# A change to a kernel

A Trainium2 kernel in raw Bass. Each change is traced through the code before it is run; then its result is given, and at the end why.

## The inputs

From the reference program:

~~~python
D_MODEL = 1024
BATCH = 1
SEQ = 512
DEPTH = 1
HG_HEADS = 8
HG_DK = 128
HG_DV = D_MODEL // HG_HEADS
HG_CHUNK = 64
RET_HEADS = 8
RET_DV = D_MODEL // RET_HEADS
RET_DK = RET_DV // 2
RET_CHUNK = 128
ROPE_BASE = 10000.0
EPS = 1e-6
HG_Q = HG_HEADS * HG_DK
HG_V = HG_HEADS * HG_DV
RET_Q = RET_HEADS * RET_DK
RET_V = RET_HEADS * RET_DV
SPLITS = [HG_Q, HG_Q, HG_V, HG_V, RET_Q, RET_Q, RET_V, RET_V, D_MODEL, D_MODEL]
D_IN = sum(SPLITS)
DEPTH_2 = 2
N_A_LAYERS = DEPTH_2 // 2
N_B_LAYERS = DEPTH_2 - N_A_LAYERS
CONV_WIDTH = 31
HEAD_DIM = 64
N_HEADS = D_MODEL // HEAD_DIM
N_KV_HEADS = N_HEADS // 4
GROUP = N_HEADS // N_KV_HEADS
WINDOW = 128
BLOCK = 128
N_BUCKETS = 32
MAX_DISTANCE = 128
D_FF = -(-8 * D_MODEL // (3 * 256)) * 256
NEG_INF = -1e30
_drawn_inputs = setup_inputs
def setup_inputs(seed=0):
    out = dict(first_inputs(seed))
    for name, value in second_inputs(seed + 1).items():
        if name != "x":
            out[name + "_2"] = value
    return out
def setup_inputs(seed=0):
    import zlib
    import numpy as np
    out = dict(_drawn_inputs(seed))
    spreads = {}
    factors = {'norm_g': 3.268,
     'b_ada': 3.12,
     'hg_lb_logits': 7.003,
     'hg_norm_g': 8.0,
     'ret_norm_g': 8.0,
     'conv_b_pw1_2': 3.627,
     'conv_ln_b_2': 3.868,
     'norm_kv_2': 4.274,
     'sinks_2': 8.0}
    for name, (base, spread) in spreads.items():
        noise = np.random.default_rng([zlib.crc32(name.encode()), seed]).standard_normal(out[name].shape)
        drawn = base * np.exp(spread * noise) if base else spread * noise
        out[name] = __import__('jax').numpy.asarray(drawn.astype(out[name].dtype))
    for name, factor in factors.items():
        out[name] = (out[name] * factor).astype(out[name].dtype)
    return out
~~~

## The kernel

This version passes the check below. Parts that the changes do not touch are left out, as marked.

~~~python
from contextlib import ExitStack
import numpy as np
import concourse.bass as bass
from concourse import mybir
F32 = mybir.dt.float32
F32R = mybir.dt.float32r
I32 = mybir.dt.int32
ACT = mybir.ActivationFunctionType
ALU = mybir.AluOpType
AX_X = mybir.AxisListType.X
P = 128
T = 512
D = 1024
KC = D // P
NT = T // P
SLOTS = 4
# ... lines 17 to 25 left out
FF_CHUNKS = 22
FF_PARTS = (8, 8, 6)
HALF = KC // 2
TH = T // 2
PAIRED = tuple(c + h * HALF for c in range(HALF) for h in range(2))
# ... lines 31 to 37 left out
DVE_CHUNKS = (0, 2, 3, 4)
# ... lines 39 to 49 left out
def tap_schedule():
    stop = {c: {SHARED_CHUNK: SHARED_AT, PART_CHUNK: PART_AT}.get(c, TAPS) for c in DVE_CHUNKS}
    done, bank, last, order, runs, n = {c: 0 for c in DVE_CHUNKS}, {}, {}, [], [], 0
# ... lines 53 to 74 left out
GROUP = P // FOLD
# ... lines 76 to 85 left out
    for layer in range(2):
        if layer == 1:
            sizes += [("kv", 4), ("q", KC), ("w_o", KC)]
        for part, n in enumerate(FF_PARTS):
            sizes += [(f"up{layer}{part}", 2 * n), (f"down{layer}{part}", KC)]
    at, starts = 0, {}
# ... lines 92 to 96 left out
START, QUADS = phase_starts()
# ... lines 98 to 111 left out
class Steps:
    def __init__(self, eng, sem):
        self.eng, self.sem = eng, sem
        self.base, self.local, self.i, self.per = 0, 0, None, 0
    def enter(self, i, per):
        self.base, self.local, self.i, self.per = self.base + self.local, 0, i, per
    def leave(self, trips):
        assert self.local == self.per, (self.local, self.per)
        self.base, self.local, self.i, self.per = self.base + trips * self.per, 0, None, 0
    def mark(self, ins):
        ins.then_inc(self.sem, 1)
        self.local += 1
        return self.local
    def wait(self, local=None):
        v = self.base + (self.local if local is None else local)
        self.eng.wait_ge(self.sem, v if self.i is None else self.i * self.per + v)
    def done(self, ins):
        self.mark(ins)
        self.wait()
def program(nc, weights, ada_in, c_in, xT, x_turned, vec_in, sinks_in, rel_in, ret_tab, lvl_in, eye_in, tri_in, hot_in, ident_in, taps_in,
            rel_scratch, glu_scratch, outT):
    ctx = ExitStack()
    with ctx:
        def sb(name, shape, dt=F32, where=ctx):
            return where.enter_context(nc.sbuf_tensor(name, shape, dt))
        def sem(name):
            return ctx.enter_context(nc.semaphore(name))
# ... lines 139 to 154 left out
        ones = ones_r[:].bitcast(F32)
# ... lines 156 to 160 left out
        sq = sb("sq", [P, 2, T])
        lnv = sb("lnv", [P, T])
        rstd = sb("rstd", [P, T])
        hbuf = sb("hbuf", [P, 4, T])
        sink = sb("sink", [P, AH])
        sink_neg = sb("sink_neg", [P, AH])
        first = ExitStack()
# ... lines 168 to 200 left out
        second = ExitStack()
# ... lines 202 to 207 left out
        res = sb("res", [P, KC, T], where=second)
# ... lines 209 to 214 left out
        early_mem = ExitStack()
        hot = sb("hot", [33, REACH + 1], where=early_mem)
        rel = sb("rel", [33, AH], where=early_mem)
        rel_rows = sb("rel_rows", [AH, REACH + 1], where=early_mem)
        early_mem.close()
        spread_part = sb("spread_part", [P, FOLD, SPREAD], where=conv_mem)
# ... lines 221 to 230 stand in the diff
        vtok = sb("vtok", [P, NT, KVH * HD], where=attn_mem)
        qT = sb("qT", [P, 2, T], where=attn_mem)
        scores = sb("scores", [P, 2, NT, BAND], where=attn_mem)
# ... lines 234 to 239 left out
        attn_mem.close()
# ... lines 241 to 244 left out
        gps = ctx.enter_context(nc.psum_tensor("gps", [P, SLOTS, T], F32))
        aps = ctx.enter_context(nc.psum_tensor("aps", [P, 4, T], F32))
# ... lines 247 to 251 left out
        evicted = [sem(f"evicted{j}") for j in range(SLOTS)]
# ... lines 253 to 267 left out
        made = sem("made")
# ... lines 269 to 273 left out
        sq_ready = sem("sq_ready")
        sq_used = sem("sq_used")
# ... lines 276 to 308 left out
        res_ready = sem("res_ready")
# ... lines 310 to 333 left out
        sum_made = sem("sum_made")
        sum_high = sem("sum_high")
        sum_low = sem("sum_low")
        diff_made = sem("diff_made")
        diff_high = sem("diff_high")
        diff_low = sem("diff_low")
        first_low = sem("first_low")
# ... lines 341 to 346 stand in the diff
        silu_ready = sem("silu_ready")
        ff_ready = sem("ff_ready")
        ff_hi = sem("ff_hi")
# ... lines 350 to 352 left out
        def vcol(name, c=0):
            return vec[:, VEC[name] + c:VEC[name] + c + 1]
# ... lines 355 to 367 left out
        def close(ap, level):
            return ap.rearrange("p (n e h) -> p n e h", e=2, h=(P >> level) // 2)
# ... lines 370 to 375 left out
        products = [hbuf[:, 0, :], hbuf[:, 1, :], hbuf[:, 2, :], sq[:, 0, :], sq[:, 1, :]]
# ... lines 377 to 379 left out
        RMS_MIX, RMS_FIRST, RMS_LN, RMS_FF0, RMS_ATTN, RMS_FF1, RMS_LAST = range(7)
        SUMS = {}
        USED = {}
        for n in range(7):
            SUMS[n] = SUMS.get(n - 1, 0) + (KC if n in (RMS_MIX, RMS_LN) else 1)
            USED[n] = USED.get(n - 1, 0) + (KC - 2 if n - 1 in (RMS_FIRST, RMS_FF0, RMS_ATTN, RMS_FF1) else 0)
# ... lines 386 to 393 stand in the diff
            a, b = w[:, 2 * s, :], w[:, 2 * s + 1, :]
            made = {} if sums is None else {f"sum{n}": sums[:, s, at, :] for at, n in enumerate((1, 2, 4))}
            return {"w11": a[:, 0:T], "w12": a[:, T:], "diff": b[:, 0:T], "w22": b[:, T:], **made}
        def ff_parts(layer):
            for part, n in enumerate(FF_PARTS):
                yield part, n, layer * FF_CHUNKS + sum(FF_PARTS[:part]), START[f"up{layer}{part}"], START[f"down{layer}{part}"]
# ... lines 400 to 470 left out
        def _(pool):
# ... lines 472 to 522 left out
            TT(total, conv[:, DVE_CHUNKS[0], :], conv[:, POOL_CHUNK, :], ALU.add).then_inc(conv_sum, 1)
# ... lines 524 to 531 left out
            def pair_low(I, f, s):
                raw, hi, lo = blocks_of(w_raw, s), blocks_of(w_hi, s, sum_hi), blocks_of(w_lo, s, sum_lo)
                pool.wait_ge(hi_ready[2 * s], I + 1)
                TT(lo["w11"], raw["w11"], hi["w11"].bitcast(F32), ALU.subtract).then_inc(first_low, 1)
                pool.wait_ge(raw_in[2 * s + 1], I * 16 + 16)
                pool.wait_ge(diff_low, f + 1)
                TT(diff[:], raw["w11"], raw["diff"], ALU.subtract).then_inc(diff_made, 1)
                TT(lo["w12"], raw["w12"], hi["w12"].bitcast(F32), ALU.subtract).then_inc(lo_ready[2 * s], 1)
                pool.wait_ge(diff_high, f + 1)
# ... lines 541 to 549 stand in the diff
            lows(START["pw2"] + 1, START["up00"])
            ffn(0)
            lows(START["kv"], START["up10"])
            ffn(1)
        @block.scalar
        def _(act):
            own = Steps(act, act_own)
            def w_high(I, j):
                act.wait_ge(raw_in[j], I * 16 + 16)
                act.wait_ge(tile_done[j], I + 1)
                nc.scalar.copy(w_hi[:, j, :], w_raw[:, j, :]).then_inc(hi_ready[j], 1)
            def ahead(I, j):
                if not isinstance(I, int) or I * SLOTS + j + 3 < QUADS * SLOTS:
                    w_high(I + (j + 3) // SLOTS, (j + 3) % SLOTS)
# ... lines 564 to 568 left out
            def rms_square(n, c, src):
                if c >= 2:
                    act.wait_ge(sum_done, SUMS[n] - KC + c - 1)
                nc.scalar.activation(sq[:, c % 2, :], src, ACT.Square).then_inc(sq_ready, 1)
            def rms_finish(n, out=rstd, bank=aps[:, 0, :]):
                act.wait_ge(sum_done, SUMS[n])
                own.done(nc.scalar.activation(lnv[:], bank, ACT.Ln, bias=eps_col[:], scale=1.0 / D))
                nc.scalar.activation(out[:], lnv[:], ACT.Exp, scale=-0.5).then_inc(rstd_ready, 1)
            def gain_high(dst, c, gain):
                nc.scalar.mul(dst[:, c, :], res[:, c, :], gain(c)).then_inc(xh_ready, 1)
# ... lines 579 to 605 left out
            with act.Fori(0, PAIRS) as p:
                def at(c):
                    return p * (PAIR_CHUNKS // SLOTS) + (START["pairs"] + c // SLOTS)
                def chunk(c):
                    ahead(at(c), c % SLOTS)
                    return full(at(c), c % SLOTS)
                def bank(u):
# ... lines 613 to 719 left out
            def residual(phase, n, gain=None, dst=None, double=None, first_ahead=0):
                tables()
                for c in range(KC):
# ... lines 723 to 729 left out
                    square = nc.scalar.activation(sq[:, c % 2, :], res[:, c, :], ACT.Square)
                    if double is not None:
                        square = nc.scalar.activation(hbuf[:, c % 2, :], res[:, c, :], ACT.Square, scale=double(c))
# ... lines 733 to 745 left out
            def tap_products(first, last):
                for i in range(max(first, 0), max(last, 0)):
                    c, k = POOL_TAPS[i]
                    src, w = glu[:, c, k:k + T], vcol("w_dw", c + k * KC)
# ... lines 750 to 758 left out
            for c in range(KC):
# ... lines 760 to 765 left out
                nc.scalar.activation(conv[:, c, :], conv[:, c, :], ACT.Sigmoid, bias=vcol("b_pw1", c + KC)).then_inc(sig_ready, 1)
                tap_products(4 * c + 8 - 2 * POOL_TAPS_FROM, 4 * c + 10 - 2 * POOL_TAPS_FROM)
            for j in range(SLOTS):
                act.wait_ge(evicted[j], START["pw2"] + 1)
# ... lines 770 to 779 left out
            nc.scalar.mul(small[:, 0, :], aps[:, 1, 0:P], -1.0 / D).then_inc(mean_small, 1)
# ... lines 781 to 786 left out
            nc.scalar.activation(small[:, 2, :], small[:, 1, :], ACT.Exp, scale=-0.5).then_inc(rstd_small, 1)
            for c in range(KC):
                act.wait_ge(h_ready, KC + c + 1)
                nc.scalar.activation(xa_hi[:, c, :], hbuf[:, c % 4, :], ACT.Silu, bias=vcol("ln_b", c)).then_inc(xh_ready, 1)
                nc.scalar.activation(conv[:, c, :], hbuf[:, c % 4, :], ACT.Silu, bias=vcol("ln_b", c)).then_inc(silu_done, 1)
            raw, high = [blocks_of(w_raw, s) for s in range(2)], [blocks_of(w_hi, s, sum_hi) for s in range(2)]
            def first_row_high(I, s):
                act.wait_ge(raw_in[2 * s], I * 16 + 16)
                act.wait_ge(tile_done[2 * s], I + 1)
                nc.scalar.copy(w_hi[:, 2 * s, :], w_raw[:, 2 * s, :]).then_inc(hi_ready[2 * s], 1)
            def last_block_high(I, s):
                act.wait_ge(raw_in[2 * s + 1], I * 16 + 16)
                act.wait_ge(tile_done[2 * s + 1], I + 1)
                nc.scalar.copy(high[s]["w22"], raw[s]["w22"]).then_inc(hi_ready[2 * s + 1], 1)
# ... lines 801 to 810 stand in the diff
                nc.scalar.copy(high[s]["diff"], diff[:]).then_inc(diff_high, 1)
            def pair_high(I, f, s, back=1):
                first_row_high(I, s)
                sums_high(I, f, s, back)
# ... lines 815 to 851 stand in the diff
                    act.wait_ge(evicted[s], I + 2)
                    nc.scalar.activation(sq[:, s, :], sq[:, s, :], ACT.Silu).then_inc(silu_ready, 1)
# ... lines 854 to 862 stand in the diff
                        I1, s1 = up + (k + 1) // 2, (k + 1) % 2
                        more = k + 1 < n
                        if more:
                            first_row_high(I1, s1)
                        else:
# ... lines 868 to 875 stand in the diff
                        if k > 0:
                            hidden_high(f - 1, k - 1, 1 - s)
                        copied(f, 3, hbuf[:, 2 * s + 1, 0:TH], UP_ROW[s])
                        if more:
                            last_block_high(I1, s1)
                            diff_to_high(I1, f + 1, s1)
                        else:
                            w_high(down, 1)
                        copied(f, 4, GATE_ROW[s][:, TH:], UP_ROW[s])
# ... lines 885 to 915 left out
            for t in range(NT):
                ins = nc.scalar.mul(vtok[:, t, :], gps[:, 2 + t // 2, (t % 2) * 2 * P:(t % 2 + 1) * 2 * P], r_col[:, 1, t:t + 1])
# ... lines 918 to 952 left out
        def _(dve):
            own = Steps(dve, dve_own)
            TT, TS, STT = nc.vector.tensor_tensor, nc.vector.tensor_scalar, nc.vector.scalar_tensor_tensor
# ... lines 956 to 1035 left out
            with dve.Fori(0, PAIRS) as p:
# ... lines 1037 to 1039 left out
                def chunk(c):
# ... lines 1041 to 1043 left out
                def bank(u):
# ... lines 1045 to 1139 left out
                def branch_column(e):
                    c = GATE_CHUNKS[e]
                    dve.wait_ge(raw_in[c % SLOTS], at(c) * 16 + 16)
                    own.done(nc.vector.tensor_tensor_reduce(
                        hbuf[:, 2:4, :].rearrange("p e t -> p (e t)"), w_raw[:, c % SLOTS, :], silu_c, op0=ALU.mult, op1=ALU.add,
                        scale=1.0, scalar=0.0, accum_out=gate_sum[:, e:e + 1]))
# ... lines 1146 to 1177 left out
                def mix(e):
                    out = mixed[:, bass.ds(p * 2 + e, 1), :].rearrange("p o (a n s) -> p o a n s", n=2, s=P)
                    a, b = (gates[:, 2 * r + e:2 * r + e + 1, :] for r in range(2))
                    TT(out[:, :, :, 0, :], *(g[:, :, 0:2 * P].rearrange("p o (a s) -> p o a s", a=2) for g in (a, b)), ALU.add)
                    back = [[T, 1], [P, 2], [-1, P]]
                    TT(out[:, :, :, 1, :], view(a, 3 * P - 1, back), view(b, 3 * P - 1, back), ALU.add).then_inc(mixed_ready, 1)
# ... lines 1184 to 1221 left out
            def residual(phase, n, scale=None, shift=None, build=None, double=False):
                def add_squares(m):
                    dve.wait_ge(sq_ready, KC * n + m + 1)
                    if m > 1:
                        dve.wait_ge(sq_used, USED[n] + m - 1)
                    ins = TT(lnv[:], sq[:, 0, :] if m == 1 else lnv[:], sq[:, m % 2, :], ALU.add)
                    if double:
                        total = hbuf[:, 2, :]
                        ins = TT(total, hbuf[:, 0, :] if m == 1 else total, hbuf[:, m % 2, :], ALU.add)
                    ins.then_inc(sq_used, 1)
# ... lines 1232 to 1236 left out
                for c in range(KC):
# ... lines 1238 to 1241 left out
                    if scale is not None:
                        ins = STT(res[:, c, :], b, scale(c), res[:, c, :], ALU.mult, ALU.add)
                    elif shift is not None:
                        ins = STT(res[:, c, :], b, shift(c), res[:, c, :], ALU.add, ALU.add)
                    else:
                        ins = TT(res[:, c, :], b, res[:, c, :], ALU.add)
# ... lines 1248 to 1265 left out
            def taps(plan):
                for c, k, b, last in plan:
                    src, w, bank = glu[:, c, k:k + T], vcol("w_dw", c + k * KC), aps[:, b, :]
# ... lines 1269 to 1274 left out
                    else:
# ... lines 1276 to 1278 left out
                        else:
                            STT(conv[:, c, :], src, w, bank, ALU.mult, ALU.add).then_inc(conv_done, 1)
            bank_of = {c: b for run in TAP_PLAN for c, _, b, _ in run}
            def halves_in(c):
                I, j = START["pw1"] + c // 2, 2 * (c % 2)
                TT(conv[:, c, :], full(I, j + 1), lnv[:], ALU.mult).then_inc(evicted[j + 1], 1)
                own.mark(TT(gps[:, j, :], full(I, j), lnv[:], ALU.mult))
                return I, j
            def gate(c, I, j, scaled_at):
                dve.wait_ge(sig_ready, c + 1)
                own.wait(scaled_at)
                STT(glu[:, c, PAD:PAD + T], gps[:, j, :], vcol("b_pw1", c), conv[:, c, :], ALU.add, ALU.mult).then_inc(evicted[j], 1)
# ... lines 1291 to 1302 left out
            TT(conv[:, PART_CHUNK, :], gps[:, 0, :], conv[:, PART_CHUNK, :], ALU.add).then_inc(part_added, 1)
            dve.wait_ge(mean_rows, 1)
            for c in range(KC):
                TT(by_tile(conv[:, c, :]), rows_of, by_tile(conv[:, c, :]), ALU.add).then_inc(center_done, 1)
# ... lines 1307 to 1310 left out
            x_build(conv, lambda c: vcol("ln_g", c), xa_hi, xa_lo)
            for c in range(KC // 2, KC):
                normed_residual(c)
# ... lines 1314 to 1386 stand in the diff
                def gate_and_up(f, I, s):
                    if f == layer * FF_CHUNKS:
                        dve.wait_ge(rstd_ready, norm + 1)
                    dve.wait_ge(tile_done[2 * s + 1], I + 2)
                    TT(sq[:, s, :], GATE_ROW[s], rstd[:], ALU.mult).then_inc(evicted[s], 1)
                    own.done(TT(UP_ROWS[s], UP_ROWS[s], halves(hbuf[:, 2 * s + 1, :]), ALU.add))
                    own.done(TT(UP_ROWS[s], UP_ROWS[s], halves(rstd[:]), ALU.mult))
                    dve.wait_ge(silu_ready, f + 1)
                    TT(UP_ROWS[s], UP_ROWS[s], halves(sq[:, s, :]), ALU.mult).then_inc(ff_ready, 1)
                def hidden_low(f, k, s):
                    dve.wait_ge(ff_hi, f + 1)
                    TT(halves(hidden_lo[:, k, :]), UP_ROWS[s], halves(hidden_hi[:, k, :]).bitcast(F32), ALU.subtract).then_inc(ff_lo, 1)
                    if s == 1:
                        for j in (2, 3):
                            dve.sem_inc(evicted[j], 1)
                for part, n, f0, up, down in ff_parts(layer):
                    for k in range(n):
# ... lines 1404 to 1409 stand in the diff
                        if k > 0:
                            hidden_low(f - 1, k - 1, 1 - s)
                        if k + 1 < n:
                            last_sum_low(f + 1, 1 - s)
                        if k + 2 < n:
                            two_sums(up + (k + 2) // 2, f + 2, s)
                    gate_and_up(f, I, s)
                    hidden_low(f, k, s)
                    if part < len(FF_PARTS) - 1:
                        f, I = f + 1, down + KC // SLOTS
                        for c in range(KC):
                            j = c % SLOTS
                            TT(res[:, c, :], full(down + c // SLOTS, j), res[:, c, :], ALU.add).then_inc(evicted[j], 1)
# ... lines 1423 to 1435 left out
            for j in range(2):
                TT(kT[:, j, :], full(START["kv"], j), rstd[:], ALU.mult).then_inc(evicted[j], 1)
            TS(sink_neg[:], sink[:], -1.0, None, ALU.mult)
            dve.wait_ge(bias_in, 16)
            def queries(c):
                STT(qT[:, c % 2, :], full(START["q"] + c // SLOTS, c % SLOTS), -HD ** -0.5, rstd[:], ALU.mult, ALU.mult)\
                    .then_inc(evicted[c % SLOTS], 1)
# ... lines 1443 to 1482 left out
        def _(pe):
# ... lines 1484 to 1538 left out
            def dense_tokens(I, j, x):
                ready(I, j)
                ready(I, j + 1)
                for t in range(NT):
                    tok = slice(t * P, (t + 1) * P)
                    out = gps[:, j + t // 2, 2 * (t % 2) * P:2 * (t % 2 + 1) * P]
# ... lines 1545 to 1547 left out
                        mm(out, x[0][:, k, tok], wh, start=k == 0, stop=False)
                        mm(out, x[1][:, k, tok], wh, start=False, stop=False)
                        last = mm(out, x[0][:, k, tok], wl, start=False, stop=k == KC - 1)
                last.then_inc(tile_done[j + 1], 1)
# ... lines 1552 to 1562 stand in the diff
                if columns:
                    for t in range(NT):
                        tok = slice(t * P, (t + 1) * P)
                        mm(aps[:, 2, t:t + 1], lnv[:, tok], ones[:, 0:1], start=True, stop=False)
                        last = mm(aps[:, 2, t:t + 1], sq[:, 1, tok], ones[:, 0:1], start=False, stop=True)
                last.then_inc(sum_done, 1)
# ... lines 1569 to 1571 left out
            pe.wait_ge(made, 1)
            for c in range(KC):
                sum_squares(RMS_MIX, c)
            def shift(c):
# ... lines 1576 to 1582 left out
            def opening(c, k0, k1):
                dense(START["pairs"], c, xa, operand=x_wait(X_MIX) if c == 0 else None, part=(k0, k1))
# ... lines 1585 to 1601 left out
            def pair(p):
# ... lines 1603 to 1606 left out
                def bank(u):
# ... lines 1608 to 1655 left out
                def attend(e, r):
# ... lines 1657 to 1669 left out
                    if r == 0:
# ... lines 1671 to 1673 left out
                        for j, (n0, n1) in enumerate(((0, 3), (3, 5), (5, 6))):
                            src = at_far[:, n0 * P:n1 * P]
                            if j == 1:
                                src = src.rearrange("p (x s) -> p x s", x=2)
                            last = mm(later(b, j + 1), values(j), src, start=False, stop=j == 2)
                    else:
                        for j in range(NT):
                            o, n = CAUSAL[j]
                            src = at_r[:, e, o:o + n]
                            if j == 2:
                                src = src.rearrange("p (x s) -> p x s", x=2)
# ... lines 1685 to 1733 left out
            def layer(phase, x, blocks=KC, operand=None, first=0):
# ... lines 1735 to 1756 left out
            def column_sums(out, src, first, last):
                for g in range(NT):
                    ins = mm(out[g * GROUP:(g + 1) * GROUP, 0:P], ones[:, 0:GROUP], src[:, g * P:(g + 1) * P], start=first, stop=last)
                return ins
            def to_rows(src):
                for g in range(NT):
                    rows = slice(g * GROUP, (g + 1) * GROUP)
                    ins = mm(aps[:, g, g * P:(g + 1) * P], fold[rows, :], src[rows, :], start=True, stop=True)
# ... lines 1765 to 1799 left out
            for c in range(KC):
                if c > 0:
                    keep_busy(1, P)
                pe.wait_ge(sq_ready, KC * RMS_LN + c + 1)
                column_sums(gps[:, 0, :], sq[:, c % 2, :], c == 0, c == KC - 1).then_inc(sum_done, 1)
# ... lines 1805 to 1807 left out
            keep_busy(6)
            dense_abreast(START["pw2"], xa, lambda k: pe.wait_ge(xh_ready, KC * X_PW2 + k + 1), x_wait(X_PW2))
            layer("pw2", xa, first=SLOTS)
# ... lines 1811 to 1823 stand in the diff
                        last = mm(out, lows[s][name][:, w], x[name][:, k, 0, :], start=False, stop=not start or k == HALF - 1, **more)
                    return last
                pe.wait_ge(ff_lo, f + 1)
                if s == 1:
                    for j in (2, 3):
                        pe.wait_ge(evicted[j], I + 1)
                pe.wait_ge(first_low, f + 1)
                product("w11", UP_ROW[s], start=True).then_inc(product_done, 1)
                pe.wait_ge(diff_low, f + 2)
                split = HALF - 1 if lead is not None else HALF
                last = product("diff", UP_SUM[s], start=True, k1=split)
                if lead is None:
                    last.then_inc(product_done, 1)
                pe.wait_ge(partial_copied, 4 * f + 1)
                pe.wait_ge(sum_low, 2 * f + 1)
                last = product("sum2", UP_ROW[s], k1=split)
                if lead is not None:
                    product("diff", UP_SUM[s], start=True, k0=split).then_inc(product_done, 1)
                    last = product("sum2", UP_ROW[s], k0=split)
                last.then_inc(product_done, 1)
                pe.wait_ge(lo_ready[2 * s], I + 2)
                product("w12", GATE_ROW[s][:, 0:TH]).then_inc(tile_done[2 * s], 1)
                pe.wait_ge(partial_copied, 4 * f + 3)
                product("sum1", UP_ROW[s]).then_inc(product_done, 1)
                pe.wait_ge(lo_ready[2 * s + 1], I + 2)
                product("w22", UP_SUM[s])
                pe.wait_ge(partial_copied, 4 * f + 4)
                pe.wait_ge(sum_low, 2 * f + 2)
                product("sum4", GATE_ROW[s][:, TH:]).then_inc(tile_done[2 * s + 1], 1)
            def ffn(layer_n, norm, x_mix, hidden):
# ... lines 1854 to 1862 stand in the diff
                        for s in range(2):
                            up_pair(i * 2 + (f0 + s), i + up, s, x_mix)
                    ready_k = lambda k: pe.wait_ge(ff_lo, f0 + k + 3)
                    if part < len(FF_PARTS) - 1:
                        with pe.Fori(0, KC // SLOTS) as i:
                            for j in range(SLOTS):
                                dense(i + down, j, hidden, n, ready_k if j == 0 else None)
                    else:
                        layer(f"down{layer_n}{part}", hidden, n, ready_k)
# ... lines 1872 to 1878 left out
            def band_scores(c):
                pe.wait_ge(evicted[c % SLOTS], START["q"] + c // SLOTS + 2)
# ... lines 1881 to 1891 left out
            def band_probs(c, e):
                pe.wait_ge(p_ready, 2 * c + e + 1)
                for x in range(2 * NT - 1):
                    n, half = (x + 1) // 2, (x + 1) % 2
# ... lines 1896 to 1952 left out
def chunk(w):
# ... lines 1954 to 1983 left out
    for layer in range(2):
# ... lines 1985 to 2052 left out
    columns = {
        "norm_g": a["norm_g"], "b_ada": a["b_ada"], "lb0": a["hg_lb_logits"][0], "lb1": a["hg_lb_logits"][1],
        "hg_norm_g": a["hg_norm_g"], "ret_norm_g": a["ret_norm_g"], "norm_mix": a["norm_mix_2"],
        "norm_ffn": a["norm_ffn_2"], "b_pw1": a["conv_b_pw1_2"], "w_dw": a["conv_w_dw_2"], "b_dw": a["conv_b_dw_2"],
        "ln_g": a["conv_ln_g_2"], "ln_b": a["conv_ln_b_2"], "b_pw2": a["conv_b_pw2_2"], "norm_kv": a["norm_kv_2"],
        "norm_final": a["norm_final_2"], "final_g": a["final_g"], "c": a["c"],
# ... lines 2059 to 2074 left out
    aps = {k: nc.dram_tensor(f"{k}_dram", v.shape, mybir.dt.from_np(v.dtype), kind="ExternalInput").ap()
           for k, v in arrays.items()}
# ... lines 2077 to 2082 left out
~~~

## The check

Each version is built for the chip and then run in the instruction-level simulator with its race detector on. The run must end, and the outputs must be finite and agree with the reference within bounds. A version can fail by a data race, a semaphore race, a deadlock, NaN or inf, wrong values, a read of memory that it has not written, or a refusal by the build. The simulator fills memory that was never written with NaN and refuses most reads of bytes that still belong to an earlier tile. The race detector takes semaphore waits and drains, with what follows from them, as order. Queue order serves between TensorE's matmuls and transposes, except in the row-tile case below; on another engine it does not order a compute instruction's write after an earlier compute instruction's read, whatever the distance. It also counts as data races, when nothing orders them, two engines on one PSUM bank and 32-partition quadrant, reads included; two matmuls from different row tiles of one tiling mode into one bank and quadrant; and two Pool instructions in which different Q7 cores both read or both write the same 16 partitions, the cores being counted from each operand's start partition. A wait on an engine's compute instruction covers its earlier compute instructions. Most reads of SBUF or PSUM bytes last written under another tensor's name are refused, padding included.

## Change 1, to the kernel above

~~~diff
--- before.py
+++ after.py
@@ -221,10 +221,14 @@
         conv_mem.close()
         mix_mem = ExitStack()
         x_blocks = sb("x_blocks", [P, 3, HALF, 2, TH], F32R, where=mix_mem)
-        sum_hi = sb("sum_hi", [P, 2, 3, T], F32R, where=mix_mem)
-        sum_lo = sb("sum_lo", [P, 2, 3, T], F32R, where=mix_mem)
+        sums = sb("sums", [P, 2, 2, 3, T], F32R, where=mix_mem)
+        sum_hi, sum_lo = sums[:, :, 0], sums[:, :, 1]
         diff = sb("diff", [P, T], where=mix_mem)
         mix_mem.close()
+        square_mem = ExitStack()
+        sb("below_squares", [P, 3 * HALF * 2 * TH + 2 * 3 * T], where=square_mem)
+        squares = sb("squares", [P, 6, T], where=square_mem)
+        square_mem.close()
         attn_mem = ExitStack()
         bias = sb("bias", [P, AH, BAND], where=attn_mem)
         kT = sb("kT", [P, 2, T], where=attn_mem)
@@ -341,6 +345,8 @@
         product_done = sem("product_done")
         partial_copied = sem("partial_copied")
         scaled = sem("scaled")
+        block_high = sem("block_high")
+        block_ready = sem("block_ready")
         mix_made = sem("mix_made")
         mix_high = sem("mix_high")
         mix_ready = sem("mix_ready")
@@ -386,8 +392,14 @@
         X_MIX, X_CONV_IN, X_PW2, X_KV, X_Q = range(5)
         UP_SUM, UP_ROW, GATE_ROW = ((aps[:, 2, 0:TH], gps[:, 2, 0:TH]), (aps[:, 3, 0:TH], gps[:, 3, 0:TH]), (gps[:, 0, :], gps[:, 1, :]))
         UP_ROWS = (aps[:, 2:4, 0:TH], gps[:, 2:4, 0:TH])
-        STAGED = aps[:, 0:2, :]
         NORM_BANK = gps[:, 1, :]
+        MIX_BANKS, BLOCK_BANKS = aps[:, 0:2, :], aps[:, 2:4, :]
+        MIX_T2, MIX_T3, MIX_T1, MIX_T4 = (MIX_BANKS[:, n // 2, n % 2 * TH:(n % 2 + 1) * TH] for n in range(4))
+        SQUARES = [sq[:, 0, :], sq[:, 1, :]] + [squares[:, n, :] for n in range(5)] + [hbuf[:, 0, :]]
+        def staged(f):
+            return gps[:, 0:2, :] if f % FF_CHUNKS == 0 else aps[:, 0:2, :]
+        def block_bank(c):
+            return hbuf[:, 2, :] if c == KC - 2 else BLOCK_BANKS[:, c % 2, :]
         def halves(ap):
             return ap.rearrange("p (a t) -> p a t", a=2)
         def blocks_of(w, s, sums=None):
@@ -541,9 +553,23 @@
                 TT(lo["diff"], diff[:], hi["diff"].bitcast(F32), ALU.subtract).then_inc(diff_low, 1)
                 pool.wait_ge(hi_ready[2 * s + 1], I + 1)
                 TT(lo["w22"], raw["w22"], hi["w22"].bitcast(F32), ALU.subtract).then_inc(lo_ready[2 * s + 1], 1)
+            def add_squares(n, first, last):
+                for m in range(first, last):
+                    pool.wait_ge(sq_ready, KC * n + m + 1)
+                    if m > 1:
+                        pool.wait_ge(sq_used, USED[n] + m - 1)
+                    TT(lnv[:], SQUARES[0] if m == 1 else lnv[:], SQUARES[m], ALU.add).then_inc(sq_used, 1)
             def ffn(layer):
                 for part, n, f0, up, down in ff_parts(layer):
-                    with pool.Fori(0, n // 2) as i:
+                    first = 0
+                    if part == 0:
+                        norm = RMS_FF1 if layer else RMS_FF0
+                        add_squares(norm, 1, 5)
+                        pair_low(up, f0, 0)
+                        add_squares(norm, 5, KC - 1)
+                        pair_low(up, f0 + 1, 1)
+                        first = 1
+                    with pool.Fori(first, n // 2) as i:
                         for s in range(2):
                             pair_low(i + up, i * 2 + (f0 + s), s)
                     lows(down, down + KC // SLOTS)
@@ -801,10 +827,10 @@
             def sums_high(I, f, s, back=1):
                 act.wait_ge(tile_done[2 * s + 1], I + 2 - back)
                 act.wait_ge(sum_made, 3 * f + 2)
-                nc.scalar.copy(sum_hi[:, s, 0:2, :], STAGED).then_inc(sum_high, 1)
+                nc.scalar.copy(sum_hi[:, s, 0:2, :], staged(f)).then_inc(sum_high, 1)
             def last_sum_high(f, s):
                 act.wait_ge(sum_made, 3 * f + 3)
-                nc.scalar.copy(high[s]["sum4"], STAGED[:, 0, :]).then_inc(sum_high, 1)
+                nc.scalar.copy(high[s]["sum4"], staged(f)[:, 0, :]).then_inc(sum_high, 1)
             def diff_to_high(I, f, s):
                 act.wait_ge(diff_made, f + 1)
                 act.wait_ge(tile_done[2 * s + 1], I + 1)
@@ -815,37 +841,81 @@
                 last_block_high(I, s)
                 diff_to_high(I, f, s)
                 last_sum_high(f, s)
+            def copied(f, step, dst, src):
+                act.wait_ge(product_done, 4 * f + step)
+                nc.scalar.copy(dst, src).then_inc(partial_copied, 1)
             def residual_mix(layer, phase, n, x_mix, first_ahead=0):
-                gain = lambda c: vcol("norm_ffn", layer * KC + c)
-                up = START[f"up{layer}0"]
-                f0 = layer * FF_CHUNKS
-                def mix_to_high(m):
+                gain = lambda c: vcol("norm_ffn", layer * KC + PAIRED[c])
+                up, f0 = START[f"up{layer}0"], layer * FF_CHUNKS
+                def scale(c):
+                    m = c // 2
+                    act.wait_ge(evicted[c % SLOTS], START[phase] + c // SLOTS + 2)
+                    if c % 2 == 0 and m > 0:
+                        act.wait_ge(mix_made, HALF * layer + m)
+                    if c % 2 == 1 and m > 0:
+                        act.wait_ge(block_ready, KC * layer + 2 * m)
+                    nc.scalar.mul(block_bank(c), res[:, PAIRED[c], :], gain(c)).then_inc(scaled, 1)
+                def top_high(m):
+                    nc.scalar.mul(x_blocks[:, 0, m, 0, :], res[:, PAIRED[2 * m], 0:TH], gain(2 * m)).then_inc(block_high, 1)
+                def bottom_high(m):
+                    nc.scalar.mul(x_blocks[:, 1:3, m, 0, :], halves(res[:, PAIRED[2 * m + 1], :]), gain(2 * m + 1)).then_inc(block_high, 1)
+                def blocks_high(m):
+                    scale(2 * m)
+                    top_high(m)
+                    scale(2 * m + 1)
+                    bottom_high(m)
+                def mixes_high(m):
                     act.wait_ge(mix_made, HALF * layer + m + 1)
-                    nc.scalar.copy(x_mix[:, :, m, 0, :], hbuf[:, 2:4, :].rearrange("p a (b t) -> p (a b) t", t=TH)).then_inc(mix_high, 1)
+                    nc.scalar.copy(x_mix[:, :, m, 0, :], MIX_BANKS.rearrange("p a (b t) -> p (a b) t", t=TH)).then_inc(mix_high, 1)
+                def square(c):
+                    nc.scalar.activation(SQUARES[c], res[:, PAIRED[c], :], ACT.Square).then_inc(sq_ready, 1)
+                def ahead_of(c):
+                    if c >= first_ahead:
+                        ahead(START[phase] + c // SLOTS, c % SLOTS)
                 tables()
-                for c in range(KC):
-                    m, half, chunk = c // 2, c % 2, PAIRED[c]
-                    if first_ahead <= c < KC - 3:
-                        ahead(START[phase] + c // SLOTS, c % SLOTS)
-                    if half == 0 and m > 0:
-                        mix_to_high(m - 1)
-                    if c == KC - 2:
-                        first_row_high(up, 0)
-                        sums_high(up, f0, 0)
-                    if c == KC - 1:
-                        last_block_high(up, 0)
-                        diff_to_high(up, f0, 0)
-                        last_sum_high(f0, 0)
-                    act.wait_ge(evicted[c % SLOTS], START[phase] + c // SLOTS + 2)
-                    nc.scalar.mul(hbuf[:, half, :], res[:, chunk, :], gain(chunk)).then_inc(scaled, 1)
-                    if half == 0:
-                        nc.scalar.mul(x_blocks[:, 0, m, 0, :], res[:, chunk, 0:TH], gain(chunk)).then_inc(mix_high, 1)
-                    else:
-                        nc.scalar.mul(x_blocks[:, 1:3, m, 0, :], halves(res[:, chunk, :]), gain(chunk)).then_inc(mix_high, 1)
-                    if c >= 2:
-                        act.wait_ge(sq_used, USED[n] + max(1, c - 2))
-                    nc.scalar.activation(sq[:, c % 2, :], res[:, chunk, :], ACT.Square).then_inc(sq_ready, 1)
-                mix_to_high(HALF - 1)
+                ahead_of(0)
+                ahead_of(1)
+                scale(0)
+                top_high(0)
+                ahead_of(2)
+                scale(1)
+                bottom_high(0)
+                ahead_of(3)
+                square(0)
+                mixes_high(0)
+                scale(2)
+                top_high(1)
+                ahead_of(4)
+                square(1)
+                scale(3)
+                bottom_high(1)
+                square(2)
+                mixes_high(1)
+                square(3)
+                scale(4)
+                top_high(2)
+                first_row_high(up, 0)
+                square(4)
+                scale(5)
+                bottom_high(2)
+                mixes_high(2)
+                sums_high(up, f0, 0)
+                last_block_high(up, 0)
+                diff_to_high(up, f0, 0)
+                square(5)
+                scale(6)
+                top_high(3)
+                last_sum_high(f0, 0)
+                square(6)
+                act.wait_ge(evicted[3], START[phase] + 3)
+                bottom_high(3)
+                act.wait_ge(evicted[0], up + 1)
+                act.wait_ge(sum_low, 2 * f0 + 2)
+                copied(f0, 1, GATE_ROW[0][:, 0:TH], UP_ROW[0])
+                act.wait_ge(mix_made, HALF * layer + HALF)
+                for n in range(2):
+                    nc.scalar.copy(x_mix[:, 2 * n:2 * n + 2, HALF - 1, 0, :], halves(MIX_BANKS[:, n, :])).then_inc(mix_high, 1)
+                square(7)
             residual_mix(0, "pw2", RMS_FF0, xb_mix, first_ahead=1)
             def ffn(layer, hidden, norm, n_next, gain=None, dst=None):
                 def silu(f, I, s):
@@ -854,9 +924,6 @@
                 def hidden_high(f, k, s):
                     act.wait_ge(ff_ready, f + 1)
                     nc.scalar.copy(halves(hidden[:, k, :]), UP_ROWS[s]).then_inc(ff_hi, 1)
-                def copied(f, step, dst, src):
-                    act.wait_ge(product_done, 4 * f + step)
-                    nc.scalar.copy(dst, src).then_inc(partial_copied, 1)
                 for part, n, f0, up, down in ff_parts(layer):
                     for k in range(n):
                         f, I, s = f0 + k, up + k // 2, k % 2
@@ -868,8 +935,11 @@
                             w_high(down, 0)
                         if k > 0:
                             silu(f - 1, up + (k - 1) // 2, 1 - s)
-                        act.wait_ge(evicted[s], I + 1)
-                        copied(f, 1, GATE_ROW[s][:, 0:TH], UP_ROW[s])
+                        if part == 0 and k == 0:
+                            act.wait_ge(sq_used, USED[norm] + 4)
+                        else:
+                            act.wait_ge(evicted[s], I + 1)
+                            copied(f, 1, GATE_ROW[s][:, 0:TH], UP_ROW[s])
                         if more:
                             sums_high(I1, f + 1, s1)
                         copied(f, 2, hbuf[:, 2 * s + 1, TH:], UP_SUM[s])
@@ -1314,73 +1384,106 @@
             raw = [blocks_of(w_raw, s) for s in range(2)]
             last_low = [blocks_of(w_lo, s, sum_lo)["sum4"] for s in range(2)]
             last_high = [blocks_of(w_hi, s, sum_hi)["sum4"] for s in range(2)]
-            first_sum, second_sum = STAGED[:, 0, :], STAGED[:, 1, :]
+            first_sum, second_sum = (lambda f: staged(f)[:, 0, :]), (lambda f: staged(f)[:, 1, :])
             def two_sums(I, f, s):
                 for j in (2 * s + 1, 2 * s):
                     dve.wait_ge(raw_in[j], I * 16 + 16)
                 if f > 0:
                     dve.wait_ge(sum_low, 2 * f)
-                TT(first_sum, raw[s]["diff"], raw[s]["w22"], ALU.add).then_inc(sum_made, 1)
+                TT(first_sum(f), raw[s]["diff"], raw[s]["w22"], ALU.add).then_inc(sum_made, 1)
                 dve.wait_ge(sum_made, 3 * f + 1)
-                TT(second_sum, first_sum, raw[s]["w11"], ALU.subtract).then_inc(sum_made, 1)
+                TT(second_sum(f), first_sum(f), raw[s]["w11"], ALU.subtract).then_inc(sum_made, 1)
             def sums_low(f, s):
                 dve.wait_ge(sum_high, 2 * f + 1)
-                TT(sum_lo[:, s, 0:2, :], STAGED, sum_hi[:, s, 0:2, :].bitcast(F32), ALU.subtract).then_inc(sum_low, 1)
+                TT(sum_lo[:, s, 0:2, :], staged(f), sum_hi[:, s, 0:2, :].bitcast(F32), ALU.subtract).then_inc(sum_low, 1)
             def last_sum(f, s):
                 dve.wait_ge(sum_low, 2 * f + 1)
-                TT(first_sum, raw[s]["w12"], second_sum, ALU.subtract).then_inc(sum_made, 1)
+                TT(first_sum(f), raw[s]["w12"], second_sum(f), ALU.subtract).then_inc(sum_made, 1)
             def last_sum_low(f, s):
                 dve.wait_ge(sum_high, 2 * f + 2)
-                TT(last_low[s], first_sum, last_high[s].bitcast(F32), ALU.subtract).then_inc(sum_low, 1)
+                TT(last_low[s], first_sum(f), last_high[s].bitcast(F32), ALU.subtract).then_inc(sum_low, 1)
             def residual_mix(layer, phase, n, x_mix, shift=None):
-                up, f0, base = START[f"up{layer}0"], layer * FF_CHUNKS, 3 * HALF * layer
-                mixes = hbuf[:, 2:4, :].rearrange("p a (b t) -> p (a b) t", t=TH)
-                def add_squares(m):
-                    dve.wait_ge(sq_ready, KC * n + m + 1)
-                    if m > 1:
-                        dve.wait_ge(sq_used, USED[n] + m - 1)
-                    TT(lnv[:], sq[:, 0, :] if m == 1 else lnv[:], sq[:, m % 2, :], ALU.add).then_inc(sq_used, 1)
-                def mix(m):
-                    a, b = hbuf[:, 0, :], hbuf[:, 1, :]
-                    dve.wait_ge(scaled, KC * layer + 2 * m + 2)
-                    own.mark(TT(mixes[:, 0, :], a[:, TH:], a[:, 0:TH], ALU.subtract))
-                    at = own.local
-                    TT(mixes[:, 2, :], b[:, TH:], a[:, TH:], ALU.subtract)
-                    own.wait(at)
-                    own.done(TT(mixes[:, 1, :], b[:, TH:], mixes[:, 0, :], ALU.subtract))
-                    TT(mixes[:, 3, :], b[:, 0:TH], mixes[:, 1, :], ALU.subtract).then_inc(mix_made, 1)
-                def low(m, step, dst, src):
-                    dve.wait_ge(mix_high, base + 3 * m + step)
-                    TT(dst[:, :, m, 1, :], src, dst[:, :, m, 0, :].bitcast(F32), ALU.subtract).then_inc(mix_ready, 1)
-                def mix_low(m):
-                    dve.wait_ge(mix_made, HALF * layer + m + 1)
-                    low(m, 3, x_mix, mixes)
-                for c in range(KC):
-                    I, j, m, chunk = START[phase] + c // SLOTS, c % SLOTS, c // 2, PAIRED[c]
-                    if c % 2 == 0 and m > 0:
-                        mix_low(m - 1)
+                up, f0 = START[f"up{layer}0"], layer * FF_CHUNKS
+                gain = lambda c: vcol("norm_ffn", layer * KC + PAIRED[c])
+                second = lambda c: res[:, PAIRED[c], TH:]
+                first = lambda c: res[:, PAIRED[c], 0:TH]
+                made = {}
+                def evict(c):
+                    I, j, chunk = START[phase] + c // SLOTS, c % SLOTS, PAIRED[c]
                     b = full(I, j)
                     if shift is not None:
                         ins = STT(res[:, chunk, :], b, shift(chunk), res[:, chunk, :], ALU.add, ALU.add)
                     else:
                         ins = TT(res[:, chunk, :], b, res[:, chunk, :], ALU.add)
                     ins.then_inc(evicted[j], 1)
-                    if c % 2 == 0:
-                        if c >= 2:
-                            add_squares(c - 1)
-                        low(m, 1, x_blocks[:, 0:1], hbuf[:, 0:1, 0:TH])
-                        if c == 4:
-                            two_sums(up, f0, 0)
-                        if c == KC - 2:
-                            sums_low(f0, 0)
-                            last_sum(f0, 0)
+                def evicted_before(c):
+                    dve.wait_ge(evicted[c % SLOTS], START[phase] + c // SLOTS + 2)
+                def top_low(m):
+                    dve.wait_ge(block_high, KC * layer + 2 * m + 1)
+                    TT(x_blocks[:, 0, m, 1, :], block_bank(2 * m)[:, 0:TH], x_blocks[:, 0, m, 0, :].bitcast(F32), ALU.subtract).then_inc(block_ready, 1)
+                def bottom_low(m):
+                    c = 2 * m + 1
+                    dve.wait_ge(block_high, KC * layer + c + 1)
+                    high = x_blocks[:, 1:3, m, 0, :].bitcast(F32)
+                    if m < HALF - 1:
+                        ins = TT(x_blocks[:, 1:3, m, 1, :], halves(block_bank(c)), high, ALU.subtract)
                     else:
-                        mix(m)
-                        low(m, 2, x_blocks[:, 1:3], halves(hbuf[:, 1, :]))
-                        if c >= 3:
-                            add_squares(c - 1)
-                mix_low(HALF - 1)
+                        ins = STT(x_blocks[:, 1:3, m, 1, :], halves(res[:, PAIRED[c], :]), gain(c), high, ALU.mult, ALU.subtract)
+                    ins.then_inc(block_ready, 1)
+                def first_mix(m):
+                    c = 2 * m
+                    if m > 0:
+                        dve.wait_ge(mix_ready, (HALF + 1) * layer + m)
+                    dve.wait_ge(scaled, (KC - 1) * layer + c + 1)
+                    evicted_before(c)
+                    made[m] = own.mark(STT(MIX_T1, second(c), gain(c), block_bank(c)[:, 0:TH], ALU.mult, ALU.subtract))
+                def mix(m):
+                    c = 2 * m + 1
+                    evicted_before(c)
+                    own.wait(made[m])
+                    at = own.mark(STT(MIX_T2, second(c), gain(c), MIX_T1, ALU.mult, ALU.subtract))
+                    STT(MIX_T3, second(c), gain(c), block_bank(c - 1)[:, TH:], ALU.mult, ALU.subtract)
+                    own.wait(at)
+                    STT(MIX_T4, first(c), gain(c), MIX_T2, ALU.mult, ALU.subtract).then_inc(mix_made, 1)
+                def mix_low(m, first=0, last=HALF, step=1):
+                    dve.wait_ge(mix_high, (HALF + 1) * layer + m + step)
+                    mixes = MIX_BANKS.rearrange("p a (b t) -> p (a b) t", t=TH)[:, first:last]
+                    TT(x_mix[:, first:last, m, 1, :], mixes, x_mix[:, first:last, m, 0, :].bitcast(F32), ALU.subtract).then_inc(mix_ready, 1)
+                evict(0)
+                evict(1)
+                top_low(0)
+                first_mix(0)
+                mix(0)
+                evict(2)
+                bottom_low(0)
+                mix_low(0)
+                top_low(1)
+                first_mix(1)
+                evict(3)
+                mix(1)
+                bottom_low(1)
+                mix_low(1)
+                evict(4)
+                top_low(2)
+                first_mix(2)
+                evict(5)
+                mix(2)
+                evicted_before(5)
+                two_sums(up, f0, 0)
+                bottom_low(2)
+                mix_low(2)
+                sums_low(f0, 0)
+                last_sum(f0, 0)
+                evict(6)
+                top_low(3)
+                first_mix(3)
                 last_sum_low(f0, 0)
+                evict(7)
+                mix(3)
+                bottom_low(3)
+                mix_low(3, 0, 2)
+                mix_low(3, 2, 4, 2)
+                dve.wait_ge(mix_ready, (HALF + 1) * (layer + 1))
                 two_sums(up, f0 + 1, 1)
             residual_mix(0, "pw2", RMS_FF0, xb_mix, shift=lambda c: vcol("b_pw2", c))
             def ffn(layer, hidden_hi, hidden_lo, norm, n_next, build=None):
@@ -1404,6 +1507,8 @@
                         f, I, s = f0 + k, up + k // 2, k % 2
                         if k > 0:
                             gate_and_up(f - 1, up + (k - 1) // 2, 1 - s)
+                        if part == 0 and k == 0:
+                            dve.wait_ge(sq_used, USED[norm] + KC - 2)
                         if k + 1 < n:
                             sums_low(f + 1, 1 - s)
                             last_sum(f + 1, 1 - s)
@@ -1552,11 +1657,11 @@
             def sum_squares(n, c):
                 pe.wait_ge(sq_ready, KC * n + c + 1)
                 mm(aps[:, 0, :], ones[:], sq[:, c % 2, :], start=c == 0, stop=c == KC - 1).then_inc(sum_done, 1)
-            def sum_running(n, double=False, columns=False, bank=aps[:, 0, :]):
+            def sum_running(n, double=False, columns=False, bank=aps[:, 0, :], last_square=sq[:, (KC - 1) % 2, :]):
                 pe.wait_ge(sq_used, USED[n] + KC - 2)
                 mm(bank, ones[:], lnv[:], start=True, stop=False)
                 pe.wait_ge(sq_ready, KC * n + KC)
-                last = mm(bank, ones[:], sq[:, 1, :], start=False, stop=True)
+                last = mm(bank, ones[:], last_square, start=False, stop=True)
                 if double:
                     mm(aps[:, 1, :], ones[:], hbuf[:, 2, :], start=True, stop=False)
                     last = mm(aps[:, 1, :], ones[:], hbuf[:, 1, :], start=False, stop=True)
@@ -1811,13 +1916,19 @@
             highs, lows = [blocks_of(w_hi, s, sum_hi) for s in range(2)], [blocks_of(w_lo, s, sum_lo) for s in range(2)]
             def up_pair(f, I, s, x_mix, lead=None):
                 x = {"w11": x_blocks[:, 0], "w12": x_blocks[:, 1], "sum4": x_blocks[:, 2],
-                     "sum1": x_mix[:, 0], "sum2": x_mix[:, 1], "diff": x_mix[:, 2], "w22": x_mix[:, 3]}
-                steps = {"w11": 1, "w12": 2, "sum4": 2}
+                     "sum2": x_mix[:, 0], "diff": x_mix[:, 1], "sum1": x_mix[:, 2], "w22": x_mix[:, 3]}
+                def input_made(name, k):
+                    if name == "w11":
+                        pe.wait_ge(block_ready, KC * lead + 2 * k + 1)
+                    elif name in ("w12", "sum4"):
+                        pe.wait_ge(block_ready, KC * lead + 2 * k + 2)
+                    else:
+                        pe.wait_ge(mix_ready, (HALF + 1) * lead + k + 1 + (k == HALF - 1 and name in ("sum1", "w22")))
                 def product(name, out, start=False, k0=0, k1=HALF):
                     more = {} if start else {"skip_group_check": True}
                     for k in range(k0, k1):
                         if lead is not None:
-                            pe.wait_ge(mix_ready, lead + 3 * k + steps.get(name, 3))
+                            input_made(name, k)
                         w = slice(k * P, (k + 1) * P)
                         mm(out, highs[s][name][:, w], x[name][:, k, 0, :], start=start and k == 0, stop=not start, **more)
                         mm(out, highs[s][name][:, w], x[name][:, k, 1, :], start=False, stop=not start, **more)
@@ -1854,9 +1965,9 @@
                 for part, n, f0, up, down in ff_parts(layer_n):
                     first = 0
                     if part == 0:
-                        up_pair(f0, up, 0, x_mix, lead=3 * HALF * layer_n)
+                        up_pair(f0, up, 0, x_mix, lead=layer_n)
                         pe.wait_ge(evicted[1], up + 1)
-                        sum_running(norm, bank=NORM_BANK)
+                        sum_running(norm, bank=NORM_BANK, last_square=SQUARES[KC - 1])
                         up_pair(f0 + 1, up, 1, x_mix)
                         first = 1
                     with pe.Fori(first, n // 2) as i:
~~~

### Trace

1. Hunks, in order.
 - Memory: `sum_hi`/`sum_lo` become views of `sums`; new `squares` [P,6,T] sits above a 9216-word filler.
 - Semaphores: `block_high`, `block_ready`.
 - Names: `MIX_BANKS`=aps 0:2, `BLOCK_BANKS`=aps 2:4, `staged(f)`=gps 0:2 at f=0,22, else aps 0:2; `block_bank(6)`=hbuf 2; eight `SQUARES`.
 - Pool: `add_squares` moves here; the first two `pair_low` calls are peeled.
 - Scalar: `residual_mix` is unrolled and holds the first `copied`.
 - Vector: `residual_mix` is unrolled; mixes go to PSUM; new `sq_used` wait in `ffn`.
 - Tensor: `last_square`, new x order, `input_made`, `lead=layer_n`.

2. Bytes of `squares`. x_blocks is 3·4·2·256 = 6144 words and one s of `sums` is 2·3·512 = 3072, together 9216. So `squares` starts at `sums[:,1]`: squares 0–2 lie on `sum_hi` s=1, squares 3–5 on `sum_lo` s=1. Can sums for f0+1 overwrite live squares? The scalar write is behind `act.wait_ge(sq_used, USED[norm] + 4)`. Sum number 4 is m=4 when counted from 1, and m=4 reads SQUARES[4] = squares 2. This covers squares 0–2. The Vector write into squares 3,4 waits for `USED[norm] + KC - 2`, which is m=6 (squares 4). Both close. The tenants before `squares` are in omitted lines.

3. Counts. `scaled`: c = 0..6 is 7 per layer, matching `(KC - 1) * layer`. `block_high` and `block_ready`: 8 per layer. `mix_high` and `mix_ready`: three plus two = 5 = HALF+1. For k=3, `sum2` and `diff` wait for 4 while `sum1` and `w22` wait for 5, matching the split `mix_low(3,0,2)` and `mix_low(3,2,4,2)`. These agree.

4. Formula order. MIX_BANKS in storage order is T2, T3, T1, T4. Old x_mix 0 was T1 (sum1), 1 was T2 (sum2), 2 was T3 (diff), 3 was T4 (w22). The new map gives sum2=0, diff=1, sum1=2, w22=3. Values are kept. Each STT has one PSUM tensor input beside `res` in SBUF, within the one-PSUM-input rule of the Trainium skill's PSUM page. T2 waits for T1 through `own.wait(made[m])`, T4 for T2 through `own.wait(at)`.

5. Mix banks between Scalar and Vector. `mixes_high(m)` waits for `mix_made`; `mix_low` waits for `mix_high`; the next `first_mix` waits for `mix_ready`. At m=3 Scalar copies bank 0 then bank 1, and Vector reads bank 0 only after the first copy. `mix_low(3,2,4,2)` needs 5. Different banks at each overlap, so this closes.

6. `staged(f0)` in gps 0,1. `two_sums` follows `evicted_before(5)`, so chunks 4 and 5 have left those banks. The next write of gps 0 is `copied(f0,1)` after `sum_low` ≥ 2·f0+2. NORM_BANK is written after `up_pair`, which itself waited for sum_low 2·f0+2. Closed. `staged(f0+1)` in aps 0,1 follows the wait for all five `mix_ready`.

7. Can Scalar hang at the early `copied(f0,1)`? It needs all of w11, so block_ready 7, from `top_low(3)`, whose `block_high` comes from the earlier `top_high(3)`. first_low comes from Pool after square(4), issued earlier. Pool's pair 0 then needs diff_high, also issued earlier. Nothing waits in a circle.

8. BLOCK_BANKS, bank 2. UP_SUM[0] is aps 2. The `diff` product waits for `diff_low` f+2, hence `diff_high`. Scalar does `diff_to_high` after `mixes_high(2)`, which waited for mix(2), the last reader of block_bank(4). c=6 uses hbuf, so bank 2 is free by then. Closed.

9. BLOCK_BANKS, bank 3. `UP_ROW[0]` is aps[:,3,0:TH]. Its first writer is `product("w11", UP_ROW[s], start=True)`. Which waits precede it at layer 0, k=0?
 - `ff_lo` ≥ 1: `ready_k` asks for f0+k+3, so two counts are given beforehand; none is inside `residual_mix`.
 - `first_low` ≥ 1: Pool, after `add_squares(norm, 1, 5)` (sq_ready of square(4)) and hi_ready[0] from `first_row_high(up, 0)`.
 - `block_ready` ≥ 1: `top_low(0)`.
 Scalar's order is `first_row_high(up,0)`, `square(4)`, `scale(5)`, `bottom_high(2)`. `scale(5)` writes `block_bank(5)` = BLOCK_BANKS[:,1] = aps bank 3, all T columns, and only later does `bottom_low(2)` on Vector read it.

10. Do later waits put scale(5) before the matmul? k=1 asks for block_ready 3 and k=2 for 5, which is `top_low(2)`. `bottom_low(2)` is increment 6, awaited only at k=3 (7), by which time three k steps have written the bank. The wait on 5 follows scale(4), not scale(5).

11. Does the preceding pw2 work order it? High copies for chunk 7 come from `ahead_of(4)`, before scale(5). Reuse of slot 3 needs chunk 3 evicted, also before. Chunk 5's eviction is a consequence of TensorE, not a wait of TensorE. The interior of `layer` is left out; the printed calls run straight from `layer("pw2", ...)` into the feed-forward part. `up_pair` waits for no `evicted` at s=0.

12. Earlier users of bank 3: bottom_low(1) precedes evict(4) on Vector, and scale(4) waits for that eviction; square(4) comes after, so first_low covers it. Only scale(5) and bottom_low(2) remain outside. In time, chunks 6 and 7 may well delay w11 beyond both, so values may be right, but distance is not an order. The same shape recurs in layer 1 with f=22.

13. Removed waits: `sq` had a two-slot reuse wait on `sq_used`; each square now has its own buffer, so it is not needed. SQUARES[7]=hbuf 0 is written last, after scale and mixes ceased using it, and `sum_running` waits for sq_ready KC·n+KC.

14. Weighing: counts, mixes, staging and squares hold. The unclosed place is aps bank 3, quadrants 0–3: a ScalarE write and VectorE read of block 5 against TensorE's w11. The forecast is a data race report; the reservation is an unseen wait in TensorE's `layer`.

Verdict before the run: it fails with a data race (chance of passing: 27 in 100).

### Result

The version failed with a data race.

~~~text
RaceCondition: Single-core race (core 0)
READ(res) without proper synchronization with prior op WRITE(res) which is DVE instruction #827, but this READ is only synchronized with DVE instructions through #826.
Prior Instruction I-4777 : DVE TensorScalarPtr out=[dt.float32@res_set+2048:[[4096, 128], [1, 512]]] in=[dt.float32@res_set+2048:[[4096, 128], [1, 512]], dt.float32@vec_set+412:[[424, 128], [1, 1]], dt.float32@rstd_set:[[512, 128], [1, 512]]] op0=AluOpType.mult reverse0=False op1=AluOpType.mult reverse1=False apply_transpose=False is_tensor_scalar_addr=False is_scalar_tensor_tensor=True is_tensor_tensor_scan=False negate_second_output=False  update:S[res_ready]++1
Current Instruction I-4784 : DVE TensorScalarPtr wait:S[tile_done1]>=28 out=[dt.float32@res_set+2048:[[4096, 128], [1, 512]]] in=[dt.float32@gps_set+512:[[2048, 128], [1, 512]], dt.float32@vec_set+388:[[424, 128], [1, 1]], dt.float32@res_set+2048:[[4096, 128], [1, 512]]] op0=AluOpType.add reverse0=False op1=AluOpType.add reverse1=False apply_transpose=False is_tensor_scalar_addr=False is_scalar_tensor_tensor=True is_tensor_tensor_scan=False negate_second_output=False  update:S[evicted1]++1
~~~

## Trying a fix

The message names DVE's `evict(1)`: it reads `gps` slot 1 and `res` at word 2048, which is chunk 4, `PAIRED[1]`. DVE instruction #827 had written that chunk, evidently in `normed_residual(4)`, and DVE is synchronized only through #826. Before the change, `low(m, 1, ...)` stood between the first two evictions; its wait on `mix_high` went through ScalarE's wait for `evicted[0]` and so covered all DVE work before `evict(0)`. The adjacent calls `evict(0)` and `evict(1)` removed that order, and the `tile_done1` wait does not supply it. A wait for the completion of `evict(0)` does, and keeps the new sequence. Separately, steps 9 to 12 leave `aps` bank 3 open between `scale(5)`, `bottom_low(2)` and `w11`; `block_ready` 6 before `w11` closes that.

~~~diff
--- before.py
+++ after.py
@@ -1451,4 +1451,5 @@
                     TT(x_mix[:, first:last, m, 1, :], mixes, x_mix[:, first:last, m, 0, :].bitcast(F32), ALU.subtract).then_inc(mix_ready, 1)
                 evict(0)
+                evicted_before(0)
                 evict(1)
                 top_low(0)
@@ -1940,4 +1941,6 @@
                         pe.wait_ge(evicted[j], I + 1)
                 pe.wait_ge(first_low, f + 1)
+                if lead is not None:
+                    pe.wait_ge(block_ready, KC * lead + 6)
                 product("w11", UP_ROW[s], start=True).then_inc(product_done, 1)
                 pe.wait_ge(diff_low, f + 2)
~~~

The wait on `evicted[0]` uses the count `scale(0)` already uses, and covers every earlier DVE write of `res`. The sixth `block_ready` of a layer is `bottom_low(2)`, so `scale(5)` and its reader precede the first `w11` matmul. Neither producer waits for an up product, so no circle forms. The remaining risk is an order hidden in left-out lines, such as a former tenant of `squares` or `lnv`, which the first race could have masked; the printed chains look closed. Chance of passing: 77 in 100.

The patched version passed the check.

The pass confirms that both hunks together satisfy the checker; the patched version was not run on a chip. The wait for `evict(0)` gives `evict(1)` real order, but holds it in layer 1 too, where the preceding `res` writes likely need none. The `block_ready` wait keeps even the first `w11` matmul behind `scale(5)` and `bottom_low(2)`, which use the same bank. No run tested either hunk alone. The message bears out the need for order before `evict(1)`, which a wait on TensorE before `w11` does not give; no message shows that the second hunk was needed, and its case rests partly on the left-out interior of `layer`. That #827 lies in `normed_residual(4)` is a guess at left-out lines.

## Why change 1 failed

By the checker's rule, Vector queue order is not read-after-write order. Before the change, the wait on `mix_high` stood between the two evictions and supplied the order. The Trainium skill's VectorE page agrees that the DRAIN does not make such a read safe, but measured that one intervening Vector op removes the stale read. `evict(0)` stands between, so on that measurement only the checker objects to this pair; a chip was not run.

The trace in hindsight. The forecast was right by a wrong cause: steps 9 to 12 decided it on `aps` bank 3 and never reached `evict(1)`. That place was a likely second fault, not run separately. The patched version closes it: `KC * lead + 6` waits for `bottom_low(2)` before `w11`. Step 11 rested on the left-out interior of `layer`.

Step 13, "after scale and mixes ceased using it", is false: they never use `hbuf` 0 now, and `block_bank` takes only `hbuf` 2. It also omits the removed `mix_high` wait between the first two evictions.

Step 4, "Each STT has one PSUM tensor input", is false at m = 3: T1 and T3 there read `block_bank(6)`, which is `hbuf` 2, so both their tensor inputs lie in SBUF. The one-PSUM-input rule is still kept.

Step 14, "The unclosed place is aps bank 3", is false: the read of `res` chunk 4 was open too.

To carry over. When a change moves or removes a wait on an engine other than TensorE, check which earlier accesses, those of the same engine included, it ordered before the instructions after it, such as the `res` writes before the first eviction. Each dependent pair of compute accesses then needs another wait or chain of waits, or, within one engine, an explicit drain.
